# A change to a kernel

A Trainium2 kernel in Tile for eight cores. Each change is traced through the code before it is run; then its result is given, and at the end why.

## The inputs

From the reference program:

~~~python
D_MODEL = 1024
BATCH = 1
SEQ = 1024
DEPTH = 1
N_HEADS = 8
HEAD_DIM = 64
V_DIM = 2 * HEAD_DIM
ATTN_QK = N_HEADS * 2 * HEAD_DIM
ATTN_V = N_HEADS * V_DIM
Q_BLOCK = 128
POOL_WINDOWS = (2, 4, 8, 16)
N_POOL_GROUPS = len(POOL_WINDOWS)
POOL_GROUP_IN = 128
POOL_IN = N_POOL_GROUPS * POOL_GROUP_IN
POOL_GROUP_OUT = D_MODEL // N_POOL_GROUPS
N_BRANCHES = 2
IN_COLS = 2 * ATTN_QK + ATTN_V + POOL_IN + N_BRANCHES * D_MODEL
D_FF = -(-8 * D_MODEL // (3 * 256)) * 256
ALPHA = (2 * DEPTH) ** 0.25
BETA = (8 * DEPTH) ** -0.25
LN_EPS = 1e-5
RMS_EPS = 1e-5
N_MOD = 6
kernel_name = "hybrid_diffattn_multipool_deepnorm_block"
_first_inputs = setup_float32
_drawn_inputs = setup_float32
def setup_float32(seed: int = 0) -> dict:
    key = jax.random.key(0)
    ks = jax.random.split(key, 20)
    n = jax.random.normal
    f32 = jnp.float32
    L, D = DEPTH, D_MODEL
    return {
        "x": n(ks[0], (BATCH, SEQ, D), f32),
        "c": n(ks[1], (BATCH, D), f32),
        "w_ada": n(ks[2], (L, D, N_MOD * D), f32) * (0.5 * D ** -0.5),
        "b_ada": n(ks[3], (L, N_MOD * D), f32) * 0.01,
        "w_in": n(ks[4], (L, D, IN_COLS), f32) * D ** -0.5,
        "lambda_q1": n(ks[5], (L, HEAD_DIM), f32) * 0.1,
        "lambda_k1": n(ks[6], (L, HEAD_DIM), f32) * 0.1,
        "lambda_q2": n(ks[7], (L, HEAD_DIM), f32) * 0.1,
        "lambda_k2": n(ks[8], (L, HEAD_DIM), f32) * 0.1,
        "sub_g": 1.0 + 0.02 * n(ks[9], (L, V_DIM), f32),
        "w_pool": n(ks[10], (L, N_POOL_GROUPS, POOL_GROUP_IN, POOL_GROUP_OUT), f32) * POOL_GROUP_IN ** -0.5,
        "pool_scale": 1.0 + 0.1 * n(ks[11], (L, D), f32),
        "w_out": n(ks[12], (L, D, D), f32) * (BETA * D ** -0.5),
        "ln1_g": 1.0 + 0.02 * n(ks[13], (L, D), f32),
        "ln1_b": 0.02 * n(ks[14], (L, D), f32),
        "w_ffn_in": n(ks[15], (L, D, 2 * D_FF), f32) * D ** -0.5,
        "w_ffn_out": n(ks[16], (L, D_FF, D), f32) * (BETA * D_FF ** -0.5),
        "ln2_g": 1.0 + 0.02 * n(ks[17], (L, D), f32),
        "ln2_b": 0.02 * n(ks[18], (L, D), f32),
    }
def setup_float32(seed=0):
    import zlib
    import numpy as np
    out = dict(_first_inputs(seed))
    spreads = {}
    factors = {'b_ada': 8.0,
     'lambda_q1': 200.0,
     'lambda_k1': 8.0,
     'lambda_q2': 8.0,
     'lambda_k2': 8.0,
     'sub_g': 46.866,
     'pool_scale': 24.286,
     'ln1_g': 21.752,
     'ln1_b': 21.79,
     'ln2_g': 24.916,
     'ln2_b': 24.381,
     'w_ffn_in': 4.001,
     'w_ffn_out': 3.888}
    for name, (base, spread) in spreads.items():
        noise = np.random.default_rng([zlib.crc32(name.encode()), seed]).standard_normal(out[name].shape)
        drawn = base * np.exp(spread * noise) if base else spread * noise
        out[name] = __import__('jax').numpy.asarray(drawn.astype(out[name].dtype))
    for name, factor in factors.items():
        out[name] = (out[name] * factor).astype(out[name].dtype)
    return out
def setup_float32(seed=0):
    import zlib
    import numpy as np
    out = dict(_drawn_inputs(seed))
    spreads = {}
    factors = {'sub_g': 2.883, 'ln1_b': 2.696, 'ln2_g': 2.98, 'ln2_b': 2.963}
    for name, (base, spread) in spreads.items():
        noise = np.random.default_rng([zlib.crc32(name.encode()), seed]).standard_normal(out[name].shape)
        drawn = base * np.exp(spread * noise) if base else spread * noise
        out[name] = __import__('jax').numpy.asarray(drawn.astype(out[name].dtype))
    for name, factor in factors.items():
        out[name] = (out[name] * factor).astype(out[name].dtype)
    return out
def setup_inputs():
    return {k: jnp.asarray(v).astype(jnp.bfloat16) for k, v in setup_float32(0).items()}
~~~

## The kernel

This version passes the check below.

~~~python
import numpy as np
import ml_dtypes
import concourse.bass as bass
import concourse.tile as tile
from concourse import mybir
from concourse.libnrt import PhysicalAddress, get_dma_mask_from_physical, logical_to_physical_core_id
F32 = mybir.dt.float32
BF = mybir.dt.bfloat16
AF = mybir.ActivationFunctionType
OP = mybir.AluOpType
AX = mybir.AxisListType
ALPHA = 2.0 ** 0.25
GROUPS = [list(range(8))]
DFF = 2816
def input_shard_spec():
    all8 = ("core_a", "core_b", "hbm")
    return {
        "c": (None, all8),
        "w_ada": (None, all8, None),
        "w_pool": (None, ("core_a", "core_b"), None, "hbm"),
        "pool_scale": (None, all8),
    }
def _tables():
    bf = ml_dtypes.bfloat16
    ident = np.eye(128, dtype=np.float32).astype(bf)
    qaug = np.zeros((8, 24, 1024), np.float32)
    kaug = np.zeros((8, 24, 1024), np.float32)
    diag = np.zeros((8, 128, 128), np.float32)
    band = np.zeros((8, 128, 5 * 128), np.float32)
    loc = np.arange(128)
    t = np.arange(1024)
    for c in range(8):
        sl = 2.0 ** (-(c + 1))
        for i in range(8):
            cols = slice(128 * i, 128 * (i + 1))
            qaug[c, 3 * i, cols] = sl * loc
            qaug[c, 3 * i + 1, cols] = 1.0
            qaug[c, 3 * i + 2, cols] = 1.0
            for j in range(8):
                sg = float(np.sign(i - j))
                kc = slice(128 * j, 128 * (j + 1))
                kaug[c, 3 * i, kc] = -sg
                kaug[c, 3 * i + 1, kc] = -sl * 128 * abs(i - j)
                kaug[c, 3 * i + 2, kc] = sl * sg * loc
        diag[c] = -sl * np.abs(loc[:, None] - loc[None, :])
        half = (2, 4, 8, 16)[c // 2] // 2
        lo = np.clip(t - half, 0, 1024)
        hi = np.clip(t + half, 0, 1024)
        cnt = (hi - lo).astype(np.float32)
        full = ((t[:, None] >= lo[None, :]) & (t[:, None] < hi[None, :])).astype(np.float32)
        full -= np.diag(cnt)
        full *= 0.5 / cnt[None, :]
        for b, (j, i) in enumerate([(0, 1), (0, 0), (1, 1), (7, 7), (2, 1)]):
            band[c, :, b * 128:(b + 1) * 128] = full[j * 128:(j + 1) * 128, i * 128:(i + 1) * 128]
    return ident, qaug.astype(bf), kaug.astype(bf), diag.astype(bf), band.astype(bf)
def kernel(tc, ins, outs):
    nc = tc.nc
    V, S, T, G, SY = nc.vector, nc.scalar, nc.tensor, nc.gpsimd, nc.sync
    ds = bass.ds
    ident_np, qaug_np, kaug_np, diag_np, band_np = _tables()
    d_ident = nc.inline_tensor(ident_np, name="c_ident")
    d_identf = nc.inline_tensor(np.eye(128, dtype=np.float32), name="c_identf")
    d_qaug = nc.inline_tensor(qaug_np, name="c_qaug")
    d_kaug = nc.inline_tensor(kaug_np, name="c_kaug")
    d_diag = nc.inline_tensor(diag_np, name="c_diag")
    d_band = nc.inline_tensor(band_np, name="c_band")
    out = outs[0]
    x = ins["x"][0]
    E_ = mybir.EngineType
    KB = 1024
    from contextlib import ExitStack
    es = ExitStack()
    with es:
        P = es.enter_context(tc.tile_pool(name="P", bufs=1))
        big = es.enter_context(tc.tile_pool(name="big", bufs=2, space=bass.MemoryType.PSUM))
        sm = es.enter_context(tc.tile_pool(name="sm", bufs=1, space=bass.MemoryType.PSUM))
        D = es.enter_context(tc.tile_pool(name="D", bufs=1, space=bass.MemoryType.DRAM))
        es.enter_context(tc.manual_schedule(engines={E_.PE, E_.DVE, E_.Activation, E_.SP, E_.Pool}))
        def pbig():
            return big.tile([128, 1024], F32, name="pb", tag="pb")
        turn = [0]
        def psm(shape, dt=F32, slot=None):
            if slot is None:
                slot = turn[0] % 4
                turn[0] += 1
            return sm.tile(shape, dt, name=f"ps{slot}", tag=f"ps{slot}")
        blocks = [list(range(a, min(a + 4, 22))) for a in range(0, 22, 4)]
        w1 = [[P.tile([128, 8, 128 * len(b)], BF, name=f"w1_{j}_{g}") for g in range(2)] for j, b in enumerate(blocks)]
        ident = P.tile([128, 128], BF, name="ident")
        xo = P.tile([128, 1024], BF, name="xo")
        modc = P.tile([128, 48], F32, name="modc")
        g1b = P.tile([128, 1024], BF, name="g1b")
        rows = {n: P.tile([128, 1024], BF, name="row_" + n) for n in ("ln1_g", "ln1_b")}
        rv = P.tile([128, 8, 128], BF, name="rv")
        mhalf = P.tile([128, 8], F32, name="mhalf")
        moddr = D.tile([48, 128], BF, name="moddr")
        M_cm = tc.tile_pool(name="M", bufs=1)
        M = M_cm.__enter__()
        E_cm = tc.tile_pool(name="E", bufs=1, side="right")
        E = E_cm.__enter__()
        wada = E.tile([128, 6144], BF, name="wada", offset=0)
        hT = E.tile([128, 8, 1024], BF, name="hT", offset=16 * KB)
        win = [E.tile([128, 8, 128], BF, name=f"win{n}", offset=(32 + 2 * n) * KB) for n in range(3)]
        wug = E.tile([128, 8, 384], BF, name="wug", offset=38 * KB)
        hown = E.tile([128, 8, 128], BF, name="hown", offset=14 * KB)
        xown = E.tile([128, 1024], BF, name="xown", offset=12 * KB)
        wo = E.tile([128, 8, 1024], BF, name="wo", offset=44 * KB)
        cc = M.tile([128, 1], BF, name="cc")
        bad = M.tile([48, 128], BF, name="bad")
        identf = M.tile([128, 128], F32, name="identf")
        qA = M.tile([128, 1024], BF, name="qA")
        qB = M.tile([128, 1024], BF, name="qB")
        kA = M.tile([128, 1024], BF, name="kA")
        kB = M.tile([128, 1024], BF, name="kB")
        diag = M.tile([128, 128], BF, name="diag")
        band = M.tile([128, 640], BF, name="band")
        lamv = M.tile([128, 4, 64], BF, name="lamv")
        subg = M.tile([128, 128], BF, name="subg")
        wp = M.tile([128, 128], BF, name="wp")
        wps = M.tile([128, 128], BF, name="wps")
        psc = M.tile([128, 128], BF, name="psc")
        gsrc = M.tile([128, 16], F32, name="gsrc")
        gall = M.tile([128, 8, 16], F32, name="gall")
        gsrc2 = M.tile([128, 32], F32, name="gsrc2")
        gall2 = M.tile([128, 8, 32], F32, name="gall2")
        colm_cm = tc.collective(replica_groups=GROUPS, shared_outs=[gall[:], gall2[:], rv[:], hT[:]], sems=7)
        colm = colm_cm.__enter__()
        rs1, rs2, rs = colm.sems[0:3]
        wadav = ins["w_ada"][0]
        S.dma_start(out=cc[:], in_=ins["c"][0].rearrange("(p o) -> p o", o=1))
        for h in range(2):
            SY.dma_start(out=wada[:, h * 1024:(h + 1) * 1024], in_=wadav[:, h * 1024:(h + 1) * 1024])
        pid = SY.partition_id()
        pg = G.partition_id()
        SY.dma_start(out=xown[:], in_=x[ds(pid * 128, 128), :])
        S.dma_start(out=ident[:], in_=d_ident[:, :])
        S.dma_start(out=bad[:], in_=ins["b_ada"][0].rearrange("(j p) -> j p", p=128))
        win_v = ins["w_in"][0].rearrange("(k p) c -> p k c", p=128)
        offs = [pid * 128, pid * 128 + 1024, pid * 128 + 2048, (pid // 2) * 128 + 3072, pid * 128 + 3584, pid * 128 + 4608]
        def load_win(n):
            dst = win[n][:] if n < 3 else wug[:, :, (n - 3) * 128:(n - 2) * 128]
            return SY.dma_start(out=dst, in_=win_v[:, :, ds(offs[n], 128)])
        G.memset(mhalf[:], -0.5)
        eps1 = P.tile([128, 1], F32, name="eps1")
        V.memset(eps1[:], 1e-5)
        wz = M.tile([128, 512], BF, name="wz")
        V.memset(wz[:], 0.0)
        eps2 = P.tile([128, 1], F32, name="eps2")
        V.memset(eps2[:], 1e-5 / ALPHA ** 2)
        dum = P.tile([128, 1], F32, name="dum")
        S.activation(dum[:], eps1[:], AF.Tanh)
        for z in (kA, kB, qA, qB):
            V.memset(z[:], 0.0)
        def rsqrt(o, i, eps):
            V.tensor_scalar(o, i, eps, None, OP.add)
            return G.tensor_tensor(o, o, mhalf[:, 0:1], OP.pow)
        def root(o, i, eps):
            S.activation(o, i, AF.Sqrt, bias=eps)
        def act_table(func):
            S.activation(dum[:], eps1[:], func)
        def after(inst, dep):
            tc.add_manual_dep(inst.ins, dep.ins.name, mybir.DependencyInfo(
                mybir.DependencyClass.Sync, mybir.DependencyReason.DATA), reason="keep the DMA queue clear")
        def pidrow(src):
            return src[ds(pg, 1), :, :].rearrange("o r c -> (o r) c")
        G.dma_start(out=kA[64:88, :], in_=pidrow(d_kaug))
        G.dma_start(out=qA[64:88, :], in_=pidrow(d_qaug))
        G.dma_start(out=diag[:], in_=pidrow(d_diag))
        cf = M.tile([128, 1], F32, name="cf")
        ct = M.tile([128, 1], F32, name="ct")
        ca = M.tile([128, 1], BF, name="ca")
        V.tensor_copy(cf[:], cc[:])
        S.activation(ct[:], cf[:], AF.Tanh, scale=0.5)
        V.scalar_tensor_tensor(ct[:], ct[:], 1.0, cf[:], OP.add, OP.mult)
        V.tensor_scalar(ca[:], ct[:], 0.5, None, OP.mult)
        pb_ = psm([128, 48], BF)
        T.transpose(pb_[:], bad[:], ident[0:48, 0:48])
        pm = psm([128, 16])
        for j in range(16):
            T.matmul(pm[:, j:j + 1], wada[:, j * 128:(j + 1) * 128], ca[:], start=True, stop=True)
        gate = V.tensor_copy(gsrc[:], pm[:])
        after(load_win(1), gate)
        load_win(0)
        for n, k in enumerate(("lambda_q1", "lambda_k1", "lambda_q2", "lambda_k2")):
            SY.dma_start(out=lamv[:, n, :], in_=ins[k][0].partition_broadcast(128))
        inc1 = colm.remote_dma_broadcast_einops(gall[:], gsrc[:], remote_sem=rs1, repeat="R p f -> S p R f")
        colm.wait_inc(rs1, inc1, acquire=[gall[:]])
        st0 = M.tile([128, 2, 6], F32, name="st0")
        for h in range(2):
            V.bn_stats(st0[:, h, :], xown[:, h * 512:(h + 1) * 512])
        mv0 = M.tile([128, 2], F32, name="mv0")
        r0 = M.tile([128, 1], F32, name="r0")
        V.bn_aggr(mv0[:], st0[:].rearrange("p a b -> p (a b)"))
        rsqrt(r0[:], mv0[:, 1:2], 1e-5)
        pw = psm([128, 512])
        for n in range(8):
            T.matmul(pw[:], wz[:, 0:128], wz[:], start=True, stop=True)
        pown = [psm([128, 4, 128], BF) for _ in range(2)]
        badT = M.tile([128, 48], F32, name="badT")
        V.tensor_copy(badT[:], pb_[:])
        for n in (1, 4):
            V.tensor_scalar(badT[:, 8 * n:8 * n + 8], badT[:, 8 * n:8 * n + 8], 1.0, None, OP.add)
        for h in range(2):
            hs = slice(h * 512, (h + 1) * 512)
            V.tensor_scalar(xown[:, hs], xown[:, hs], mv0[:, 0:1], r0[:], OP.subtract, OP.mult)
            for k in range(4 * h, 4 * h + 4):
                T.transpose(pown[k % 2][:, k // 2, :], xown[:, k * 128:(k + 1) * 128], ident[:])
        V.tensor_reduce(modc[:, 0:16], gall[:].rearrange("p r j -> p j r"), AX.X, OP.add)
        V.tensor_tensor(modc[:, 0:16], modc[:, 0:16], badT[:, 0:16], OP.add)
        for n in range(10):
            T.matmul(pw[:], wz[:, 0:128], wz[:], start=True, stop=True)
        for n in range(4):
            k = 2 * n
            V.tensor_scalar(hown[:, k, :], pown[0][:, n, :], modc[:, 8 + k:9 + k], modc[:, k:k + 1], OP.mult, OP.add)
            S.activation(hown[:, k + 1, :], pown[1][:, n, :], AF.Identity, bias=modc[:, k + 1:k + 2], scale=modc[:, 9 + k:10 + k])
            inch = colm.remote_dma_broadcast_einops(
                hT[:, k:k + 2, :].rearrange("p k (r t) -> p k r t", r=8), hown[:, k:k + 2, :],
                remote_sem=colm.sems[3 + n], repeat="R p k t -> S p k R t")
            colm.wait_inc(colm.sems[3 + n], inch, acquire=[hT[:, k:k + 2, :]])
        pq0 = psm([128, 512], slot=2)
        pk = [pbig(), pbig()]
        first = None
        for n in range(4):
            for m in range(3):
                for k in (2 * n, 2 * n + 1):
                    rhs = hT[:, k, 512 * (m == 2):512 * (m == 2) + 512]
                    mm = T.matmul(pq0[:] if m == 0 else pk[m - 1][:, 0:512], win[min(m, 1)][:, k, :], rhs, start=(k == 0), stop=(k == 7))
                    if first is None:
                        first = mm
        after(load_win(2), first)
        for n in (3, 4, 5):
            load_win(n)
        G.dma_start(out=kB[0:24, :], in_=pidrow(d_kaug))
        G.dma_start(out=qB[0:24, :], in_=pidrow(d_qaug))
        G.dma_start(out=subg[:], in_=ins["sub_g"][0].partition_broadcast(128))
        G.dma_start(out=psc[:], in_=ins["pool_scale"][0].partition_broadcast(128))
        G.dma_start(out=wp[:], in_=ins["w_pool"][0].rearrange("o c e -> (o c) e"))
        G.dma_start(out=band[:], in_=pidrow(d_band))
        G.dma_start(out=identf[:], in_=d_identf[:, :])
        for h in range(2):
            SY.dma_start(out=wada[:, 2048 + h * 2048:4096 + h * 2048], in_=wadav[:, 2048 + h * 2048:4096 + h * 2048])
        SY.dma_start(out=xo[:], in_=x.rearrange("(p s) d -> p s d", s=8)[:, ds(pid, 1), :].rearrange("p o d -> p (o d)"))
        wov = ins["w_out"][0].rearrange("(k p) n -> p k n", p=128)
        for k in range(0, 8, 2):
            SY.dma_start(out=wo[:, k:k + 2, :], in_=wov[:, k:k + 2, :])
        for n in rows:
            SY.dma_start(out=rows[n][:], in_=ins[n][0].partition_broadcast(128))
        w1v = ins["w_ffn_in"][0].rearrange("(k p) c -> p k c", p=128)
        def load_w1(j, dep=None):
            a = blocks[j][0] * 128
            n = len(blocks[j]) * 128
            for g in range(2):
                for k in range(0, 8, 4):
                    ld = SY.dma_start(out=w1[j][g][:, k:k + 4, :], in_=w1v[:, k:k + 4, g * DFF + a:g * DFF + a + n])
                    if dep is not None:
                        after(ld, dep)
                        dep = None
        lp = M.tile([128, 2, 64], F32, name="lp")
        ls = M.tile([128, 2], F32, name="ls")
        nlam = M.tile([128, 1], F32, name="nlam")
        subh = M.tile([128, 128], BF, name="subh")
        V.tensor_tensor(lp[:, 0, :], lamv[:, 0, :], lamv[:, 1, :], OP.mult)
        V.tensor_tensor(lp[:, 1, :], lamv[:, 2, :], lamv[:, 3, :], OP.mult)
        V.tensor_reduce(ls[:], lp[:], AX.X, OP.add)
        S.activation(ls[:], ls[:], AF.Exp)
        V.tensor_tensor(nlam[:], ls[:, 1:2], ls[:, 0:1], OP.subtract)
        V.tensor_scalar(nlam[:], nlam[:], -0.2, None, OP.add)
        lo, hi = slice(0, 512), slice(512, 1024)
        S.activation(qA[0:64, lo], pq0[0:64, :], AF.Copy, scale=0.125)
        S.activation(kA[0:64, lo], pk[0][0:64, 0:512], AF.Copy)
        V.tensor_copy(kA[0:64, hi], pk[1][0:64, 0:512])
        S.activation(kB[64:128, lo], pk[0][64:128, 0:512], AF.Copy)
        V.tensor_copy(kB[64:128, hi], pk[1][64:128, 0:512])
        S.activation(qB[64:128, lo], pq0[64:128, :], AF.Copy, scale=0.125)
        def q_rest():
            pq1 = psm([128, 512], slot=0)
            for k in range(8):
                T.matmul(pq1[:], win[0][:, k, :], hT[:, k, hi], start=(k == 0), stop=(k == 7))
            S.activation(qA[0:64, hi], pq1[0:64, :], AF.Copy, scale=0.125)
            S.activation(qB[64:128, hi], pq1[64:128, :], AF.Copy, scale=0.125)
        vv = M.tile([128, 8, 128], BF, name="vv")
        uu = M.tile([128, 8, 128], BF, name="uu")
        th = M.tile([128, 8, 256], BF, name="th")
        sgA = M.tile([128, 8, 128], BF, name="sgA")
        pgt = M.tile([128, 8, 128], BF, name="pgt")
        pTs = M.tile([128, 8, 128], BF, name="pTs")
        def vproj(h):
            pv = psm([128, 4, 128], slot=1 + h)
            for j in range(4):
                t = 4 * h + j
                for k in range(8):
                    T.matmul(pv[:, j, :], hT[:, k, t * 128:(t + 1) * 128], win[2][:, k, :], start=(k == 0), stop=(k == 7))
            S.activation(vv[:, 4 * h:4 * h + 4, :], pv[:], AF.Copy)
        def small_prep():
            G.tensor_scalar(subh[:], subg[:], 0.4, None, OP.mult)
            G.tensor_tensor(wps[:], wp[:], psc[:], OP.mult)
        def mod_rest():
            pm2 = psm([128, 32], slot=1)
            for j in range(32):
                T.matmul(pm2[:, j:j + 1], wada[:, (16 + j) * 128:(17 + j) * 128], ca[:], start=True, stop=True)
            dep = S.activation(gsrc2[:], pm2[:], AF.Copy)
            inc2 = colm.remote_dma_broadcast_einops(gall2[:], gsrc2[:], remote_sem=rs2, repeat="R p f -> S p R f")
            colm.wait_inc(rs2, inc2, acquire=[gall2[:]])
            load_w1(0, dep)
            load_w1(1)
        def mod_cols():
            V.tensor_reduce(modc[:, 16:48], gall2[:].rearrange("p r j -> p j r"), AX.X, OP.add)
            V.tensor_tensor(modc[:, 16:48], modc[:, 16:48], badT[:, 16:48], OP.add)
            V.tensor_scalar(modc[:, 16:24], modc[:, 16:24], 1.0 / ALPHA, None, OP.mult)
            V.tensor_scalar(modc[:, 40:48], modc[:, 40:48], 0.5 / ALPHA, None, OP.mult)
        def mod_rows():
            pr_ = psm([48, 128], slot=0)
            T.matmul(pr_[:], modc[:], identf[:], start=True, stop=True)
            mrow = M.tile([48, 128], BF, name="mrow")
            V.tensor_copy(mrow[:], pr_[:])
            SY.dma_start(out=moddr[:], in_=mrow[:])
            SY.dma_start(out=g1b[:], in_=modf[2048:3072].partition_broadcast(128))
        def fold_g1(eng, k):
            eng.tensor_tensor(wo[:, k, 512:1024], wo[:, k, 512:1024], g1b[:, 512:1024], OP.mult)
        modf = moddr[:].rearrange("r f -> (r f)")
        A_cm = tc.tile_pool(name="A", bufs=2)
        A = A_cm.__enter__()
        RC = 128.0 ** -0.5
        st = {}
        def warm(slot=None):
            pw_ = pbig() if slot is None else psm([128, 512], slot=slot)
            T.matmul(pw_[:, 0:512], ident[:], hT[:, 0, 0:512], start=True, stop=True)
        def qkmm(i, m):
            q_, k_ = ((qA, kA), (qB, kB))[m]
            qs = slice(i * 128, (i + 1) * 128)
            ps = pbig()
            for h in range(2):
                isd = (i // 4 == h)
                T.matmul(ps[:, h * 512:(h + 1) * 512], q_[:, qs], k_[:, h * 512:(h + 1) * 512], start=True, stop=not isd)
                if isd:
                    T.matmul(ps[:, qs], ident[:], diag[:], start=False, stop=True)
            st[i, "ps", m] = ps
        def smax(i, m):
            if m == 0:
                st[i, "nm"] = A.tile([128, 2], F32, name="nm", bufs=3)
                st[i, "sm"] = A.tile([128, 2], F32, name="sums", bufs=3)
            V.tensor_reduce(st[i, "nm"][:, m:m + 1], st[i, "ps", m][:], AX.X, OP.max, negate=True)
        def sexp(i, m):
            pe = A.tile([128, 1024], BF, name=f"p{m}")
            S.activation(pe[:], st[i, "ps", m][:], AF.Exp, bias=st[i, "nm"][:, m:m + 1], accum_out=st[i, "sm"][:, m:m + 1])
            st[i, "p", m] = pe
        def sscale(i):
            s0 = st[i, "sm"][:, 0:1]
            es_ = A.tile([128, 1], F32, name="es_", bufs=4)
            sn = A.tile([128, 1], F32, name="sn", bufs=3)
            G.tensor_scalar(sn[:], s0, nlam[:], None, OP.mult)
            G.tensor_scalar(es_[:], s0, s0, 1e-5, OP.mult, OP.mult)
            st[i, "es"], st[i, "sn"] = es_, sn
        def ugp(i):
            pu = psm([128, 384], slot=0)
            for k in range(8):
                T.matmul(pu[:], hT[:, k, i * 128:(i + 1) * 128], wug[:, k, :], start=(k == 0), stop=(k == 7))
            st[i, "pu"] = pu
        def ugp_evac(i):
            pu = st[i, "pu"]
            S.activation(uu[:, i, :], pu[:, 0:128], AF.Copy)
            S.activation(th[:, i, :], pu[:, 128:384], AF.Tanh, scale=0.5)
            G.tensor_tensor(sgA[:, i, :], th[:, i, 0:128], subh[:], OP.mult)
            G.tensor_tensor(sgA[:, i, :], sgA[:, i, :], subh[:], OP.add)
        def coef(i):
            s_ = st[i, "sm"]
            cf_ = A.tile([128, 1], F32, name="cf_")
            V.reciprocal(cf_[:], s_[:, 1:2])
            st[i, "cf"] = cf_
        def comb(i):
            cf_ = st[i, "cf"]
            p0, p1 = st[i, "p", 0], st[i, "p", 1]
            V.tensor_scalar(p1[:], p1[:], st[i, "sn"][:], cf_[:], OP.mult, OP.mult)
            V.tensor_tensor(p0[:], p0[:], p1[:], OP.add)
        def atrans(i):
            aT = A.tile([128, 8, 128], BF, name="aT")
            st[i, "aT"] = aT
            pa = psm([128, 8, 128], BF, slot=2)
            for j in range(8):
                T.transpose(pa[:, j, :], st[i, "p", 0][:, j * 128:(j + 1) * 128], ident[:])
            S.activation(aT[:], pa[:], AF.Copy)
        def av(i):
            pop = psm([128, 256], slot=1 if i < 6 else 2)
            po = pop[:, 0:128]
            st[i, "p2"] = pop[:, 128:256]
            for j in range(8):
                T.matmul(po, st[i, "aT"][:, j, :], vv[:, j, :], start=(j == 0), stop=(j == 7))
            st[i, "po"] = po
        def half_big():
            return big.tile([128, 4, 128], BF, name="pb", tag="pb")
        def trans_half(src, dst, pa, h, eng):
            for j in range(4):
                T.transpose(pa[:, j, :], src[:, (4 * h + j) * 128:(4 * h + j + 1) * 128], ident[:])
            if eng is S:
                S.activation(dst[:, 4 * h:4 * h + 4, :], pa[:], AF.Copy)
            else:
                V.tensor_copy(dst[:, 4 * h:4 * h + 4, :], pa[:])
        def last_trans(m):
            aT = A.tile([128, 8, 128], BF, name="aT", tag=("aT", "p1")[m])
            st[7, "aT", m] = aT
            if m == 0:
                pa = big.tile([128, 8, 128], BF, name="pb", tag="pb")
                for j in range(8):
                    T.transpose(pa[:, j, :], st[7, "p", 0][:, j * 128:(j + 1) * 128], ident[:])
                V.tensor_copy(aT[:], pa[:])
            else:
                trans_half(st[7, "p", 1], aT, half_big(), 0, S)
                trans_half(st[7, "p", 1], aT, psm([128, 4, 128], BF, slot=3), 1, V)
        def last_av(m):
            if m == 0:
                st[7, "pop"] = psm([128, 384], slot=3)
                st[7, "p2"] = st[7, "pop"][:, 256:384]
            for j in range(8):
                T.matmul(st[7, "pop"][:, m * 128:(m + 1) * 128], st[7, "aT", m][:, j, :], vv[:, j, :], start=(j == 0), stop=(j == 7))
        def last_join():
            pop = st[7, "pop"]
            po = A.tile([128, 128], F32, name="po7", bufs=1)
            cs = A.tile([128, 1], F32, name="cs7", bufs=1)
            V.tensor_scalar(cs[:], st[7, "cf"][:], st[7, "sn"][:], None, OP.mult)
            V.tensor_copy(po[:], pop[:, 0:128])
            V.scalar_tensor_tensor(po[:], pop[:, 128:256], cs[:], po[:], OP.mult, OP.add)
            st[7, "po"] = po[:]
        def rms(i):
            po = st[i, "po"]
            sq = A.tile([128, 128], F32, name="sq")
            ss = A.tile([128, 1], F32, name="ss")
            S.activation(sq[:], po, AF.Square, scale=RC, accum_out=ss[:])
            if i < 6:
                G.tensor_scalar(ss[:], ss[:], st[i, "es"][:], None, OP.add)
                G.tensor_tensor(ss[:], ss[:], mhalf[:, 0:1], OP.pow)
            else:
                root(ss[:], ss[:], st[i, "es"][:])
            st[i, "ss"] = ss
        def pool1(*tiles):
            pp = psm([128, len(tiles), 128], slot=3 if len(tiles) == 1 else 0)
            for c, i in enumerate(tiles):
                srcs = [(i, 1 if i == 0 else (3 if i == 7 else 2))]
                if i > 0:
                    srcs.append((i - 1, 0))
                if i < 7:
                    srcs.append((i + 1, 4))
                for n, (j, b) in enumerate(srcs):
                    T.matmul(pp[:, c, :], uu[:, j, :], band[:, b * 128:(b + 1) * 128], start=(n == 0), stop=(n == len(srcs) - 1))
            S.activation(pTs[:, tiles[0]:tiles[-1] + 1, :], pp[:], AF.Copy)
        def pool2(i):
            T.matmul(st[i, "p2"], pTs[:, i, :], wps[:], start=True, stop=True)
        def gate_pool(i):
            p2 = st[i, "p2"]
            V.scalar_tensor_tensor(pgt[:, i, :], th[:, i, 128:256], 1.0, p2, OP.add, OP.mult)
        def premix(i):
            mx = A.tile([128, 128], F32, name="mx7")
            V.tensor_tensor(mx[:], st[i, "po"], sgA[:, i, :], OP.mult)
            gate_pool(i)
            st[i, "mx"] = mx
        tot = [0]
        def mix(i):
            mxb = A.tile([128, 128], BF, name="mxb", bufs=8)
            if i < 6:
                mx = A.tile([128, 128], BF, name="mx")
                V.scalar_tensor_tensor(mx[:], st[i, "po"], st[i, "ss"][:], sgA[:, i, :], OP.mult, OP.mult)
                G.tensor_tensor(mxb[:], mx[:], pgt[:, i, :], OP.add)
            else:
                V.reciprocal(st[i, "ss"][:], st[i, "ss"][:])
                V.scalar_tensor_tensor(mxb[:], st[i, "mx"][:], st[i, "ss"][:], pgt[:, i, :], OP.mult, OP.add)
            tot[0] += colm.remote_dma_broadcast_einops(
                rv[16 * i:16 * i + 16, :, :], mxb[:], remote_sem=rs, rearrange="R (b S) c -> S b R c")
        qkmm(0, 0)
        smax(0, 0)
        qkmm(0, 1)
        smax(0, 1)
        sexp(0, 0)
        sscale(0)
        vproj(0)
        qkmm(1, 0)
        sexp(0, 1)
        smax(1, 0)
        vproj(1)
        ugp(0)
        small_prep()
        ugp_evac(0)
        coef(0)
        for i in range(1, 7):
            qkmm(i, 1)
            sexp(i, 0)
            sscale(i)
            smax(i, 1)
            comb(i - 1)
            ugp(i)
            sexp(i, 1)
            if i >= 2:
                av(i - 2)
                pool2(i - 2)
                rms(i - 2)
            ugp_evac(i)
            qkmm(i + 1, 0)
            atrans(i - 1)
            smax(i + 1, 0)
            if i >= 2:
                gate_pool(i - 2)
                mix(i - 2)
            coef(i)
            pool1(i - 1)
            if i == 1:
                mod_rest()
            if i == 2:
                q_rest()
                mod_cols()
            if i == 3:
                load_w1(2)
                load_w1(3)
            if i == 4:
                mod_rows()
            if i == 6:
                V.tensor_scalar(rows["ln1_g"][:, 512:1024], rows["ln1_g"][:, 512:1024], -1.0, None, OP.mult)
        qkmm(7, 1)
        sexp(7, 0)
        sscale(7)
        smax(7, 1)
        av(5)
        pool2(5)
        rms(5)
        ugp(7)
        sexp(7, 1)
        ugp_evac(7)
        comb(6)
        last_trans(0)
        last_trans(1)
        pool1(6, 7)
        aT6 = A.tile([128, 8, 128], BF, name="aT")
        st[6, "aT"] = aT6
        trans_half(st[6, "p", 0], aT6, psm([128, 4, 128], BF, slot=2), 0, V)
        trans_half(st[6, "p", 0], aT6, half_big(), 1, S)
        act_table(AF.Sqrt)
        gate_pool(5)
        mix(5)
        coef(7)
        last_av(0)
        last_av(1)
        pool2(7)
        last_join()
        rms(7)
        premix(7)
        av(6)
        pool2(6)
        rms(6)
        mix(7)
        premix(6)
        mix(6)
        for n in range(10):
            warm()
        colm.wait_inc(rs, tot[0], acquire=[rv[:]])
        colm_cm.__exit__(None, None, None)
        A_cm.__exit__(None, None, None)
        M_cm.__exit__(None, None, None)
        F = es.enter_context(tc.tile_pool(name="F", bufs=1, reuse_waits="tile"))
        HS = [slice(0, 512), slice(512, 1024)]
        pr = psm([128, 4, 128], BF)
        pr2 = psm([128, 4, 128], BF)
        for j in range(8):
            T.transpose((pr, pr2)[j // 4][:, j % 4, :], rv[:, j, :], ident[:])
        mT = F.tile([128, 4, 128], BF, name="mT")
        mT2 = F.tile([128, 4, 128], BF, name="mT2")
        gate = V.tensor_copy(mT[:], pr[:])
        S.activation(mT2[:], pr2[:], AF.Copy)
        for k in range(8):
            fold_g1(V, k)
        g2b = F.tile([128, 1024], BF, name="g2b")
        after(SY.dma_start(out=g2b[:], in_=modf[5120:6144].partition_broadcast(128)), gate)
        for n in ("ln2_g", "ln2_b"):
            rows[n] = F.tile([128, 1024], BF, name="row_" + n)
            SY.dma_start(out=rows[n][:], in_=ins[n][0].partition_broadcast(128))
        w2 = [E.tile([128, 1024], BF, name=f"w2_{b}", offset=2 * b * KB) for b in range(22)]
        w2v = ins["w_ffn_out"][0].rearrange("(k p) n -> p k n", p=128)
        for j, blk in enumerate(blocks):
            for b in blk:
                SY.dma_start(out=w2[b][:], in_=w2v[:, b, :])
            if j + 4 < len(blocks):
                load_w1(j + 4)
        def warm2(n):
            for _ in range(n):
                pw_ = psm([128, 512])
                T.matmul(pw_[:], ident[:], mT_w[:], start=True, stop=True)
        def ln_begin(name, srcs):
            s6 = F.tile([128, 4, 6], F32, name="st" + name)
            c = 0
            mv = F.tile([128, 2], F32, name="mv" + name)
            r = F.tile([128, 1], F32, name="r" + name)
            for h in range(2):
                for src in srcs(h):
                    V.bn_stats(s6[:, c, :], src)
                    c += 1
            V.bn_aggr(mv[:], s6[:, 0:c, :].rearrange("p a b -> p (a b)"))
            return mv, r
        def wout(h):
            if h == 0:
                py = psm([128, 512])
                for k in range(8):
                    T.matmul(py[:], (mT, mT2)[k // 4][:, k % 4, :], wo[:, k, HS[0]], start=(k == 0), stop=(k == 7))
                V.tensor_tensor(t[:, HS[0]], py[:], g1b[:, HS[0]], OP.mult)
                V.tensor_tensor(t[:, HS[0]], t[:, HS[0]], xo[:, HS[0]], OP.add)
                return [t[:, 0:256], t[:, 256:512]]
            for n, q in enumerate(z1):
                cs = slice(512 + 256 * n, 768 + 256 * n)
                T.matmul(q, ident[:], xo[:, cs], start=True, stop=False)
                for k in range(8):
                    T.matmul(q, (mT, mT2)[k // 4][:, k % 4, :], wo[:, k, cs], start=False, stop=(k == 7))
            return z1
        def neg_centre(tl):
            for n in (0, 1):
                S.activation(nz[:, n * 256:(n + 1) * 256], tl[n], AF.Identity, bias=mv[:, 0:1], scale=-1.0)
        mT_w = wo[:, 0, 0:512]
        z1 = [pbig()[:, 0:256] for _ in range(2)]
        t = F.tile([128, 1024], BF, name="t")
        x1 = F.tile([128, 1024], BF, name="x1")
        nz = F.tile([128, 512], BF, name="nz")
        mv, r_ = ln_begin("z1", wout)
        root(r_[:], mv[:, 1:2], eps2[:])
        warm2(8)
        wz = F.tile([128, 128], BF, name="wz2")
        G.tensor_copy(wz[:], ident[:])
        neg_centre(z1)
        V.scalar_tensor_tensor(t[:, HS[0]], t[:, HS[0]], mv[:, 0:1], rows["ln1_g"][:, HS[0]], OP.subtract, OP.mult)
        V.reciprocal(r_[:], r_[:])
        V.tensor_tensor(t[:, HS[1]], nz[:], rows["ln1_g"][:, HS[1]], OP.mult)
        S.activation(t[:, HS[1]], t[:, HS[1]], AF.Copy, scale=r_[:])
        V.scalar_tensor_tensor(x1[:, HS[0]], t[:, HS[0]], r_[:], rows["ln1_b"][:, HS[0]], OP.mult, OP.add)
        def x1_half(h):
            if h == 1:
                V.tensor_tensor(x1[:, HS[1]], t[:, HS[1]], rows["ln1_b"][:, HS[1]], OP.add)
            return [x1[:, HS[h]]]
        for n in range(5):
            pw_ = psm([128, 512])
            T.matmul(pw_[:], wz[:], wo[:, 0, 0:512], start=True, stop=True)
        mv, r_ = ln_begin("x1", x1_half)
        for h in range(2):
            for n in range(4):
                pw_ = psm([128, 512])
                T.matmul(pw_[:], ident[:], x1[:, HS[h]], start=True, stop=True)
        root(r_[:], mv[:, 1:2], eps1[:])
        act_table(AF.Tanh)
        V.reciprocal(r_[:], r_[:])
        h2 = F.tile([128, 1024], BF, name="h2")
        ph = [psm([128, 4, 128], BF, slot=n) for n in range(2)]
        h2T = [F.tile([128, 4, 128], BF, name=f"h2T{n}") for n in range(2)]
        for h in range(2):
            V.tensor_scalar(h2[:, HS[h]], x1[:, HS[h]], mv[:, 0:1], r_[:], OP.subtract, OP.mult)
            for k in range(4 * h, 4 * h + 4):
                T.transpose(ph[h][:, k % 4, :], h2[:, k * 128:(k + 1) * 128], ident[:])
        for k in range(8):
            if k < 4:
                S.activation(h2T[0][:, k, :], ph[0][:, k, :], AF.Identity, bias=modc[:, 24 + k:25 + k], scale=modc[:, 32 + k:33 + k])
            else:
                V.tensor_scalar(h2T[1][:, k - 4, :], ph[1][:, k - 4, :], modc[:, 32 + k:33 + k], modc[:, 24 + k:25 + k], OP.mult, OP.add)
        KO = (0, 4, 1, 5, 2, 6, 3, 7)
        gath = E.tile([128, 8, 1024], BF, name="gath", offset=44 * KB)
        cg_cm = tc.collective(replica_groups=GROUPS, shared_outs=[gath[:]], sems=15)
        cg = cg_cm.__enter__()
        FT = es.enter_context(tc.tile_pool(name="FT", bufs=3))
        py0 = pbig()[:, 0:512]
        py1 = [psm([128, 256], slot=3)[:], pbig()[:, 0:256]]
        acts = {}
        def ffn1(j):
            blk = blocks[j]
            n = len(blk) * 128
            pgq = psm([128, 512], slot=(2 * j + 2) % 3)
            puq = psm([128, 512], slot=2 * j % 3)
            for g, dst in enumerate((pgq, puq)):
                for bi in range(len(blk)):
                    for k in KO:
                        T.matmul(dst[:, bi * 128:(bi + 1) * 128], w1[j][g][:, k, bi * 128:(bi + 1) * 128],
                                 h2T[k // 4][:, k % 4, :], start=(k == 0), stop=(k == 7))
            tht = FT.tile([128, 512], F32, name="tht")
            act = FT.tile([128, 512], BF, name="act")
            S.activation(tht[:, 0:n], pgq[:, 0:n], AF.Tanh, scale=0.5)
            V.scalar_tensor_tensor(tht[:, 0:n], tht[:, 0:n], 1.0, pgq[:, 0:n], OP.add, OP.mult)
            V.tensor_tensor(act[:, 0:n], tht[:, 0:n], puq[:, 0:n], OP.mult)
            acts[j] = act
        def ffn2(j, parts):
            for n in parts:
                q, cs = ((py0, HS[0]), (py1[0], slice(512, 768)), (py1[1], slice(768, 1024)))[n]
                for bi, b in enumerate(blocks[j]):
                    T.matmul(q, acts[j][:, bi * 128:(bi + 1) * 128], w2[b][:, cs], start=False, stop=(b == 21))
        def fold(j):
            for b in blocks[j]:
                V.tensor_tensor(w2[b][:], w2[b][:], g2b[:], OP.mult)
        T.matmul(py0, ident[:], x1[:, HS[0]], start=True, stop=False)
        for n, q in enumerate(py1):
            T.matmul(q, ident[:], x1[:, 512 + 256 * n:768 + 256 * n], start=True, stop=False)
        nb = len(blocks)
        for j in range(nb):
            fold(j)
            if j == 2:
                V.tensor_scalar(rows["ln2_g"][:, 512:1024], rows["ln2_g"][:, 512:1024], -1.0, None, OP.mult)
            ffn1(j)
            if 1 <= j < nb - 1:
                ffn2(j - 1, (0, 1, 2) if j < nb - 2 else (0,))
        for j, n in ((nb - 2, 0), (nb - 3, 1), (nb - 3, 2), (nb - 1, 0), (nb - 2, 1), (nb - 1, 1), (nb - 2, 2), (nb - 1, 2)):
            ffn2(j, (n,))
        act_table(AF.Sqrt)
        ob = F.tile([128, 1024], BF, name="ob")
        mv, r_ = ln_begin("z2", lambda h: py1 if h else [py0[:, 0:256], py0[:, 256:512]])
        root(r_[:], mv[:, 1:2], eps2[:])
        neg_centre(py1)
        PARTS = [slice(0, 256), slice(256, 512), slice(512, 1024)]
        for cs in PARTS:
            if cs.start < 512:
                V.scalar_tensor_tensor(t[:, cs], py0[:, cs], mv[:, 0:1], rows["ln2_g"][:, cs], OP.subtract, OP.mult)
            else:
                V.tensor_tensor(t[:, HS[1]], nz[:], rows["ln2_g"][:, HS[1]], OP.mult)
            if cs.start == 0:
                V.reciprocal(r_[:], r_[:])
            V.scalar_tensor_tensor(ob[:, cs], t[:, cs], r_[:], rows["ln2_b"][:, cs], OP.mult, OP.add)
        ov = out[0].rearrange("(p s) d -> p s d", s=8)
        for arm in tc.SwitchCoreId([E_.Pool, E_.SP]):
            rank = arm.logical % 8
            me = int(arm) % 128
            def phys(r):
                return logical_to_physical_core_id(arm.logical - rank + r, arm.node_id_4)
            root = phys(0)
            pa = PhysicalAddress.from_phys(root, node_id=arm.node_id_4)
            if rank:
                for n, cs in enumerate(PARTS):
                    cg.remote_dma(gath[:, rank, cs], ob[:, cs], remote_sem=cg.sems[2 * rank + n // 2 - 1], pid=pa.pnc, routing_id=pa.rid,
                                  dma_engine_mask=get_dma_mask_from_physical(me, root))
            else:
                cg.wait_entry_barrier(synchronizes=[gath[:]])
                for cs in PARTS[0:2]:
                    SY.dma_start(out=ov[:, 0, cs], in_=ob[:, cs])
                order = [(1, 2, 0), (0, 1, 1), (4, 6, 0), (2, 4, 0), (6, 8, 0), (1, 2, 1), (4, 6, 1), (2, 4, 1), (6, 8, 1)]
                for ra, rb, h in order:
                    for r in range(max(ra, 1), rb):
                        cg.wait_inc(cg.sems[2 * r + h - 1], (2 - h) * get_dma_mask_from_physical(phys(r), root).bit_count(),
                                    acquire=[gath[:, r, HS[h]]])
                    if ra:
                        SY.dma_start(out=ov[:, ra:rb, HS[h]], in_=gath[:, ra:rb, HS[h]])
                    else:
                        SY.dma_start(out=ov[:, 0, HS[h]], in_=ob[:, HS[h]])
        cg_cm.__exit__(None, None, None)
        E_cm.__exit__(None, None, None)
~~~

## The check

Each version is built for the chip and then run in the instruction-level simulator with its race detector on. The run must end, and the outputs must be finite and agree with the reference within bounds. A version can fail by a data race, a semaphore race, a deadlock, NaN or inf, wrong values, a read of memory that it has not written, or a refusal by the build. The simulator fills memory that was never written with NaN and refuses most reads of bytes that still belong to an earlier tile. Tile gives a tile its slot at its first write; tiles of one tag take their slots in the order in which the code first writes them, while other ready work may be reordered; a deadlock over slots is found when the kernel is built.

## Change 1, to the kernel above

~~~diff
--- before.py
+++ after.py
@@ -434,13 +434,13 @@
         def pool1(*tiles):
             pp = psm([128, len(tiles), 128], slot=3 if len(tiles) == 1 else 0)
             for c, i in enumerate(tiles):
-                srcs = [(i, 1 if i == 0 else (3 if i == 7 else 2))]
+                srcs = [(i, 1 if i == 0 else (3 if i == 7 else 2), 0, 128)]
                 if i > 0:
-                    srcs.append((i - 1, 0))
+                    srcs.append((i - 1, 0, 0, 8))
                 if i < 7:
-                    srcs.append((i + 1, 4))
-                for n, (j, b) in enumerate(srcs):
-                    T.matmul(pp[:, c, :], uu[:, j, :], band[:, b * 128:(b + 1) * 128], start=(n == 0), stop=(n == len(srcs) - 1))
+                    srcs.append((i + 1, 4, 120, 128))
+                for n, (j, b, ca_, cb_) in enumerate(srcs):
+                    T.matmul(pp[:, c, ca_:cb_], uu[:, j, :], band[:, b * 128 + ca_:b * 128 + cb_], start=(n == 0), stop=(n == len(srcs) - 1))
             S.activation(pTs[:, tiles[0]:tiles[-1] + 1, :], pp[:], AF.Copy)
         def pool2(i):
             T.matmul(st[i, "p2"], pTs[:, i, :], wps[:], start=True, stop=True)
@@ -554,14 +554,19 @@
         M_cm.__exit__(None, None, None)
         F = es.enter_context(tc.tile_pool(name="F", bufs=1, reuse_waits="tile"))
         HS = [slice(0, 512), slice(512, 1024)]
-        pr = psm([128, 4, 128], BF)
-        pr2 = psm([128, 4, 128], BF)
-        for j in range(8):
-            T.transpose((pr, pr2)[j // 4][:, j % 4, :], rv[:, j, :], ident[:])
-        mT = F.tile([128, 4, 128], BF, name="mT")
-        mT2 = F.tile([128, 4, 128], BF, name="mT2")
-        gate = V.tensor_copy(mT[:], pr[:])
-        S.activation(mT2[:], pr2[:], AF.Copy)
+        MP = ((0, 2, V), (2, 5, S), (5, 8, V))
+        mT = {}
+        gate = None
+        for n, (ka, kb, eng) in enumerate(MP):
+            pr = psm([128, 4, 128], BF, slot=n)
+            mt = F.tile([128, kb - ka, 128], BF, name=f"mT{n}")
+            for k in range(ka, kb):
+                T.transpose(pr[:, k - ka, :], rv[:, k, :], ident[:])
+                mT[k] = mt[:, k - ka, :]
+            if eng is S:
+                S.activation(mt[:], pr[:, 0:kb - ka, :], AF.Copy)
+            else:
+                gate = V.tensor_copy(mt[:], pr[:, 0:kb - ka, :])
         for k in range(8):
             fold_g1(V, k)
         g2b = F.tile([128, 1024], BF, name="g2b")
@@ -595,7 +600,7 @@
             if h == 0:
                 py = psm([128, 512])
                 for k in range(8):
-                    T.matmul(py[:], (mT, mT2)[k // 4][:, k % 4, :], wo[:, k, HS[0]], start=(k == 0), stop=(k == 7))
+                    T.matmul(py[:], mT[k], wo[:, k, HS[0]], start=(k == 0), stop=(k == 7))
                 V.tensor_tensor(t[:, HS[0]], py[:], g1b[:, HS[0]], OP.mult)
                 V.tensor_tensor(t[:, HS[0]], t[:, HS[0]], xo[:, HS[0]], OP.add)
                 return [t[:, 0:256], t[:, 256:512]]
@@ -603,7 +608,7 @@
                 cs = slice(512 + 256 * n, 768 + 256 * n)
                 T.matmul(q, ident[:], xo[:, cs], start=True, stop=False)
                 for k in range(8):
-                    T.matmul(q, (mT, mT2)[k // 4][:, k % 4, :], wo[:, k, cs], start=False, stop=(k == 7))
+                    T.matmul(q, mT[k], wo[:, k, cs], start=False, stop=(k == 7))
             return z1
         def neg_centre(tl):
             for n in (0, 1):
@@ -637,21 +642,28 @@
                 pw_ = psm([128, 512])
                 T.matmul(pw_[:], ident[:], x1[:, HS[h]], start=True, stop=True)
         root(r_[:], mv[:, 1:2], eps1[:])
-        act_table(AF.Tanh)
         V.reciprocal(r_[:], r_[:])
         h2 = F.tile([128, 1024], BF, name="h2")
-        ph = [psm([128, 4, 128], BF, slot=n) for n in range(2)]
-        h2T = [F.tile([128, 4, 128], BF, name=f"h2T{n}") for n in range(2)]
-        for h in range(2):
-            V.tensor_scalar(h2[:, HS[h]], x1[:, HS[h]], mv[:, 0:1], r_[:], OP.subtract, OP.mult)
-            for k in range(4 * h, 4 * h + 4):
-                T.transpose(ph[h][:, k % 4, :], h2[:, k * 128:(k + 1) * 128], ident[:])
-        for k in range(8):
-            if k < 4:
-                S.activation(h2T[0][:, k, :], ph[0][:, k, :], AF.Identity, bias=modc[:, 24 + k:25 + k], scale=modc[:, 32 + k:33 + k])
-            else:
-                V.tensor_scalar(h2T[1][:, k - 4, :], ph[1][:, k - 4, :], modc[:, 32 + k:33 + k], modc[:, 24 + k:25 + k], OP.mult, OP.add)
-        KO = (0, 4, 1, 5, 2, 6, 3, 7)
+        HP = ((0, 2, S), (2, 4, V), (4, 5, S), (5, 8, V))
+        h2T = {}
+        parts = []
+        for n, (ka, kb, eng) in enumerate(HP):
+            parts.append((psm([128, 4, 128], BF, slot=(n + 3) % 4), F.tile([128, kb - ka, 128], BF, name=f"h2T{n}")))
+            for k in range(ka, kb):
+                if k % 4 == 0:
+                    hs = HS[k // 4]
+                    V.tensor_scalar(h2[:, hs], x1[:, hs], mv[:, 0:1], r_[:], OP.subtract, OP.mult)
+                T.transpose(parts[n][0][:, k - ka, :], h2[:, k * 128:(k + 1) * 128], ident[:])
+                h2T[k] = parts[n][1][:, k - ka, :]
+        for n, (ka, kb, eng) in enumerate(HP):
+            for k in range(ka, kb):
+                src = parts[n][0][:, k - ka, :]
+                if eng is S:
+                    S.activation(h2T[k], src, AF.Identity, bias=modc[:, 24 + k:25 + k], scale=modc[:, 32 + k:33 + k])
+                else:
+                    V.tensor_scalar(h2T[k], src, modc[:, 32 + k:33 + k], modc[:, 24 + k:25 + k], OP.mult, OP.add)
+        act_table(AF.Tanh)
+        KO = (0, 2, 1, 3, 4, 5, 6, 7)
         gath = E.tile([128, 8, 1024], BF, name="gath", offset=44 * KB)
         cg_cm = tc.collective(replica_groups=GROUPS, shared_outs=[gath[:]], sems=15)
         cg = cg_cm.__enter__()
@@ -665,10 +677,12 @@
             pgq = psm([128, 512], slot=(2 * j + 2) % 3)
             puq = psm([128, 512], slot=2 * j % 3)
             for g, dst in enumerate((pgq, puq)):
-                for bi in range(len(blk)):
-                    for k in KO:
-                        T.matmul(dst[:, bi * 128:(bi + 1) * 128], w1[j][g][:, k, bi * 128:(bi + 1) * 128],
-                                 h2T[k // 4][:, k % 4, :], start=(k == 0), stop=(k == 7))
+                order = [(bi, k) for bi in range(len(blk)) for k in KO]
+                if j == 0 and g == 0:
+                    order = [(bi, k) for k in KO for bi in range(len(blk))]
+                for o, (bi, k) in enumerate(order):
+                    T.matmul(dst[:, bi * 128:(bi + 1) * 128], w1[j][g][:, k, bi * 128:(bi + 1) * 128],
+                             h2T[k], start=(o == 0 if j == 0 and g == 0 else k == 0), stop=(o == len(order) - 1 if j == 0 and g == 0 else k == 7))
             tht = FT.tile([128, 512], F32, name="tht")
             act = FT.tile([128, 512], BF, name="act")
             S.activation(tht[:, 0:n], pgq[:, 0:n], AF.Tanh, scale=0.5)
~~~

### Trace

1. The hunks in order.
   - `pool1`: neighbour matmuls write only columns 0:8 or 120:128 of `pp`, with `band` sliced to match.
   - `mT`: two transpose tiles become three on slots 0, 1, 2. `mT` becomes a dict, and `turn` is no longer advanced here.
   - `wout`: two of its matmul lines use `mT[k]`.
   - `h2`: `ph` becomes four PSUM tiles on slots 3, 0, 1, 2 and `h2T` becomes a dict over four F tiles. `act_table(AF.Tanh)` moves after the evacuations, and `KO` changes.
   - `ffn1`: for j=0, g=0 the order is k outer and block inner, with a single `start` and a single `stop`.

2. Do the cut columns of `pool1` lose band weights? The largest `half` is 8. Band block 0 is `full[0:128, 128:256]`. A source s ≤ 127 needs s ≥ t-8, so t ≤ 135, which is columns 0..7. Band block 4 is `full[256:384, 128:256]`. A source s ≥ 256 needs s < t+8, so t ≥ 249, which is columns 121..127. The slices 0:8 and 120:128 cover both, and the dropped entries are zero because `np.diag(cnt)` touches only blocks with j equal to i. The values stay equal.

3. Are the partial accumulations sound? For i=1, the first matmul covers `pp[:, 0, 0:128]` with start. Then 0:8 is written with start=False, then 120:128 with start=False and stop. All bits in columns 0..127 were set by the first matmul, so the two add. For i=0 the list is (0, band 1) then (1, band 4). For `pool1(6, 7)`, c=0 finishes three matmuls before c=1 starts. The start of c=1 clears the bits of the bank, but the data of c=0 stays and nothing more accumulates there. Columns 8..119 never see a stop matmul; by the Trainium skill's PSUM page `last_mm` behaves as flag 0. `qkmm` has the same form, with a full-width start and a narrow `diag` finish.

4. The `mT` tiles: trips are n=0 (k 0,1), n=1 (k 2,3,4) and n=2 (k 5,6,7). Each `pr` is [128,4,128] BF, 1 KiB, in its own tag and bank. Blocks written are 2, 3, 3, and the evacuations read `0:kb-ka`, the same counts, so the unwritten tail is never read. `mT[0..7]` are all bound before `wout`. `gate` is the VectorE copy of n=2, set before `after(...)` uses it. F holds 512+768+768 = 2048 bytes, as before.

5. Are slots 0, 1, 2 free then? The last users are `pool1(6, 7)` on 0, evacuated by ScalarE; `av(5)` on 1, read by `rms(5)`, `gate_pool(5)` and `mix(5)`; and `av(6)` on 2, read through `premix(6)` and `mix(6)`. All of those readers stand earlier in the code and none needs a later TensorE instruction.

6. The changed rotation: unslotted calls before this point are `pb_`, `pm`, `pw` and two `pown`, so `turn` is 5. `py` now takes slot 1 (formerly 7 % 4 = 3). It waits for the ScalarE copy of n=1, which needs no later TensorE instruction. `warm2(8)` runs over turns 6..13: slots 2, 3, 0, 1, 2, 3, 0, 1. Its fourth tile waits for VectorE to read `py` into `t`, a read that needs `py` and `g1b`. The next 5 and 8 warm tiles end at turn 27. They have no readers, so each slot passes on after its matmul. No cycle appears.

7. The `h2` halves: k runs 0,1 / 2,3 / 4 / 5,6,7. `k % 4 == 0` fires at k=0 in part 0 and k=4 in part 2, so each half of `h2` is written by VectorE before its first transpose. `parts` gets slots 3, 0, 1, 2. The evacuation indices match: part 3, k=7 reads block 2, which was written. `modc` columns 24+k and 32+k are unchanged. The tiles are 512+512+256+768 = 2048 bytes, the old total.

8. Could TensorE and a reader meet in one bank? The four parts lie in four tags, and every evacuation stands in the code after all eight transposes. ScalarE reads slots 3 and 1 while VectorE reads 0 and 2. Tile orders transpose before reader within each tile, so different engines stay in different banks.

9. Does moving the Tanh dummy hurt? The `Identity` activations now run before the Tanh load. The skill's ScalarE page says cheap functions such as copy and identity sit in every set as filler and that loads are placed automatically, so values do not depend on the dummy. `dum` has no other use between.

10. Slot successors: `py1[0]` takes slot 3 after part 0 is evacuated by ScalarE. `ffn1(0)` takes slot 2 for `pgq` (part 3, VectorE) and 0 for `puq` (part 1, VectorE). `ffn1(1)` takes slot 1 for `pgq` (part 2, ScalarE) and 2 for `puq`, after the reads of the first `pgq`. Each evacuation needs no later TensorE instruction, and VectorE meets `fold(0)` after its evacuations. This closes without a wait cycle.

11. The single start in `ffn1(0)`: `order` is (0,0),(1,0),(2,0),(3,0),(0,2),... up to (3,7), 32 matmuls. Does the missing start for blocks 1..3 leave stale accumulation? `pgq` is [128,512] F32, exactly one 2 KiB bank, and M is 128. The first matmul therefore clears the bits of the whole bank on all four quadrants. Block 1 at k=0 finds clear bits, overwrites and sets them; at k=2 it adds. The PSUM page gives this as a valid idiom: `first_mm` only on the first matmul in the bank, later groups on disjoint columns. No other start hits this bank before o=31. A start per block in this interleaved order would have cleared the bits of the other blocks' partial sums, and the code avoids that.

12. The remaining groups: for g=1 or j>0 the order is block outer, and `KO` = (0,2,1,3,4,5,6,7) begins with 0 and ends with 7, each k once. The start and stop tests stay right. For j=5 there are two blocks, and `n` is 256. The list comprehension does not rebind `n`; `parts` in `ffn2` is a parameter, and `order` inside `ffn1` is local.

13. Weighing: no fault was met. The riskiest new access is the start=False write of blocks 1..3 in `pgq`. It is closed by the `start=(o == 0 ...)` matmul, which clears the whole bank before them. A small doubt remains over how the builder treats an opening write without a start. The forecast is a pass.

Verdict before the run: it passes the check (chance of passing: 87 in 100).

### Result

The version passed the check.

## Why change 1 passed

A near version read memory that it had not written, or went out of bounds:

~~~text
concourse.bass_interp.WorkerFailure: Worker process crashed during simulation: 1 (exit code 1), 2 (exit code 1), 3 (exit code 1), 4 (exit code 1), 5 (exit code 1), 6 (exit code 1), 7 (exit code 1), 8 (exit code 1)
Worker 1 raised RuntimeError: Attempt to read data for sbuf tensor act_1440 (id: 219) accessed memory that's potentially conflicting with
- pgt_353 (line 285, id: 72)
(The other workers' errors are in this exception's `raised`, and on stderr.)
~~~

From that version to this one:

~~~diff
--- before.py
+++ after.py
@@ -681,7 +681,7 @@
                 if j == 0 and g == 0:
                     order = [(bi, k) for k in KO for bi in range(len(blk))]
-                for n, (bi, k) in enumerate(order):
+                for o, (bi, k) in enumerate(order):
                     T.matmul(dst[:, bi * 128:(bi + 1) * 128], w1[j][g][:, k, bi * 128:(bi + 1) * 128],
-                             h2T[k], start=(n == 0 if j == 0 and g == 0 else k == 0), stop=(n == len(order) - 1 if j == 0 and g == 0 else k == 7))
+                             h2T[k], start=(o == 0 if j == 0 and g == 0 else k == 0), stop=(o == len(order) - 1 if j == 0 and g == 0 else k == 7))
             tht = FT.tile([128, 512], F32, name="tht")
             act = FT.tile([128, 512], BF, name="act")
~~~

The easiest break was a Python name. Inside `ffn1`, `n = len(blk) * 128` is set before the matmul loop and used after it: `tht[:, 0:n]`, `pgq[:, 0:n]`, `act[:, 0:n]`. The new loop, `for o, (bi, k) in enumerate(order)`, counts in `o`, so `n` stays 512 for the five four-block groups and 256 for the last. All of `act` that `ffn2` reads is therefore written.

The near version counted in `n`. After the g=1 loop it held the last index: 31 for 32 matmuls, 15 in the last group. Tanh and both VectorE lines would then fill 31 of 512 columns, while `ffn2` takes `acts[j][:, bi * 128:(bi + 1) * 128]`. The message names `act_1440` overlapping `pgt_353`, a tile of the closed pool M: bytes never rewritten there. It does not name the reader; likely that is the first `ffn2` matmul, whose first block already runs past column 31. The deciding rule is the code's Python scoping; the message shows the stale bytes.

The accumulation is also sound. One start at `o == 0` clears the bits of the whole 2 KiB bank `pgq` fills, and blocks 1 to 3 overwrite, then add on disjoint columns, the idiom of the Trainium skill's PSUM page.

On a chip. No chip run of this version is shown, and a pass in the simulator leaves that open.

The trace in hindsight. The forecast was right. Step 11 decided the accumulation, and step 12 the name, with "`n` is 256" in the last group and the comprehension not rebinding it; the near run shows this was the live risk. Step 12 did not quote the `enumerate` loop whose counter `o` keeps `n` intact, and step 13 ranked the start flag as riskiest instead. Recounting slots, bytes, turns and band columns: these hold. Step 5 has one false detail: for i = 6, `mix` reads the SBUF tile `st[i, "mx"]`, so the PSUM tile of `av(6)` is read by `rms(6)` and `premix(6)` and not by `mix(6)`. Its conclusion stands, because those readers also come earlier in the code. The pass settles, for the build and the simulator, step 13's doubt over how the builder treats an opening write without a start; no step rested on left-out lines.

To carry over. When a rewritten loop gains an `enumerate` counter, check that its name is not one that later lines of the same function still use as a width or bound.
